# A change to a kernel

A Trainium2 kernel in Tile. Each change is traced through the code before it is run; then its result is given, and at the end why.

## The inputs

From the reference program:

~~~python
D_MODEL = 1024
BATCH = 1
SEQ = 1024
DEPTH = 1
CHUNK = 64
N_META = 16
EPS = 1e-6
ATT_HEADS = 8
ATT_KV_HEADS = 2
ATT_HEAD_DIM = 64
WINDOW = 128
WINDOW_CHUNKS = WINDOW // CHUNK
GLA_HEADS = 4
GLA_DK = 64
GLA_DV = 128
GLA_GATE_RANK = 16
GLA_GATE_TEMP = 16.0
D_FF = 2816
ATT_Q = ATT_HEADS * ATT_HEAD_DIM
ATT_KV = ATT_KV_HEADS * ATT_HEAD_DIM
GLA_QK = GLA_HEADS * GLA_DK
GLA_V = GLA_HEADS * GLA_DV
SPLITS = (ATT_Q, ATT_KV, ATT_KV, GLA_QK, GLA_QK, GLA_V, GLA_V, GLA_GATE_RANK, D_MODEL, D_MODEL)
D_IN = ATT_Q + 2 * ATT_KV + 2 * GLA_QK + 2 * GLA_V + GLA_GATE_RANK + 2 * D_MODEL
kernel_name = "hybrid_swa_sink_alibi_gla_macaron_meta"
_drawn_inputs = setup_inputs
def setup_inputs(seed: int = 0) -> dict:
    key = jax.random.key(seed)
    ks = jax.random.split(key, 24)
    f32 = jnp.float32
    def nrm(k, shape, scale):
        return jax.random.normal(k, shape, f32) * scale
    def gain(k, shape):
        return 1.0 + 0.02 * jax.random.normal(k, shape, f32)
    return {
        "x": nrm(ks[0], (BATCH, SEQ, D_MODEL), 1.0),
        "meta_tokens": nrm(ks[1], (N_META, D_MODEL), 1.0),
        "ffn1_norm": gain(ks[2], (DEPTH, D_MODEL)),
        "ffn1_w_gate": nrm(ks[3], (DEPTH, D_MODEL, D_FF), D_MODEL ** -0.5),
        "ffn1_w_up": nrm(ks[4], (DEPTH, D_MODEL, D_FF), D_MODEL ** -0.5),
        "ffn1_w_down": nrm(ks[5], (DEPTH, D_FF, D_MODEL), D_FF ** -0.5),
        "mix_norm": gain(ks[6], (DEPTH, D_MODEL)),
        "w_in": nrm(ks[7], (DEPTH, D_MODEL, D_IN), D_MODEL ** -0.5),
        "gla_gate_w": nrm(ks[8], (DEPTH, GLA_GATE_RANK, GLA_QK), GLA_GATE_RANK ** -0.5),
        "gla_gate_b": nrm(ks[9], (DEPTH, GLA_QK), 0.1),
        "gla_out_norm": gain(ks[10], (DEPTH, GLA_DV)),
        "att_sinks": nrm(ks[11], (DEPTH, ATT_HEADS), 1.0),
        "w_branch_att": nrm(ks[12], (DEPTH, ATT_Q, D_MODEL), ATT_Q ** -0.5),
        "w_branch_gla": nrm(ks[13], (DEPTH, GLA_V, D_MODEL), GLA_V ** -0.5),
        "w_out": nrm(ks[14], (DEPTH, D_MODEL, D_MODEL), D_MODEL ** -0.5),
        "ffn2_norm": gain(ks[15], (DEPTH, D_MODEL)),
        "ffn2_w_gate": nrm(ks[16], (DEPTH, D_MODEL, D_FF), D_MODEL ** -0.5),
        "ffn2_w_up": nrm(ks[17], (DEPTH, D_MODEL, D_FF), D_MODEL ** -0.5),
        "ffn2_w_down": nrm(ks[18], (DEPTH, D_FF, D_MODEL), D_FF ** -0.5),
        "final_norm": gain(ks[19], (D_MODEL,)),
    }
def setup_inputs(seed=0):
    import zlib
    import numpy as np
    out = dict(_drawn_inputs(seed))
    spreads = {}
    factors = {'ffn1_norm': 5.711,
     'mix_norm': 4.098,
     'gla_gate_b': 3.993,
     'gla_out_norm': 8.0,
     'att_sinks': 64.0,
     'ffn2_norm': 20.742,
     'final_norm': 8.045}
    for name, (base, spread) in spreads.items():
        noise = np.random.default_rng([zlib.crc32(name.encode()), seed]).standard_normal(out[name].shape)
        drawn = base * np.exp(spread * noise) if base else spread * noise
        out[name] = __import__('jax').numpy.asarray(drawn.astype(out[name].dtype))
    for name, factor in factors.items():
        out[name] = (out[name] * factor).astype(out[name].dtype)
    return out
~~~

## The kernel

This version passes the check below. Parts that the changes do not touch are left out, as marked.

~~~python
from contextlib import ExitStack
import concourse.bass as bass
import concourse.tile as tile
from concourse import mybir
from concourse.masks import make_identity
from concourse._compat import with_exitstack
F32 = mybir.dt.float32
F32R = mybir.dt.float32r
BF16 = mybir.dt.bfloat16
U32 = mybir.dt.uint32
I32 = mybir.dt.int32
AF = mybir.ActivationFunctionType
ALU = mybir.AluOpType
PSUM = bass.MemoryType.PSUM
P = 128
D = 1024
KT = D // P
# ... lines 18 to 33 left out
):
# ... lines 35 to 44 left out
        return psp.tile([P, 512], F32, tag="ps", name=name)
# ... lines 46 to 71 left out
    def mm(ps, wh, wl, xh, xl, between=()):
        n = len(wh)
        for k in range(n):
            if k < len(between):
                between[k]()
            nc.tensor.matmul(ps, wh[k], xh[k], start=(k == 0), stop=False)
            nc.tensor.matmul(ps, wh[k], xl[k], start=False, stop=False)
            nc.tensor.matmul(ps, wl[k], xh[k], start=False, stop=(k == n - 1))
# ... lines 80 to 82 left out
    class Weights:
        def __init__(self, ws, rs):
            self.ws, self.rs, self.i, self.j = ws, rs, 0, 0
        def raw(self, views, eng=None):
            pool = self.rs[self.j % len(self.rs)]
            self.j += 1
            raw = pool.tile([P, 1024], F32, tag="raw", name="raw")
            for rows, dst, src in views:
                (eng or nc.sync).dma_start(out=dst(raw[rows, :]), in_=src)
            return raw
        def cut(self, raw, cols=1024, eng=None, pinned=False):
# ... lines 94 to 103 left out
    ALLROWS = slice(0, P)
    def cols_view(w, c0, m=P, k=KT):
# ... lines 106 to 109 left out
    def ktiles(hl, m=P, k=KT):
# ... lines 111 to 113 left out
    NAMES = [n for _, _, n in PRODUCTS]
    WHERE = ((0, 0), (0, 0), (0, 1), (4, 1), (4, 1), (0, 1), (4, 0))
    WB = 512
# ... lines 117 to 120 left out
        return r_main.tile([P, 1024], F32, tag="raw", name="raw")
# ... lines 122 to 129 left out
    class Seven:
# ... lines 131 to 157 left out
        def plain_raw(self, views, raw=None):
            raw = raw or raw_tile()
            for rows, dst, src in views:
                nc.sync.dma_start(out=dst(raw[rows, :]), in_=src)
            return raw
        def plain_cut(self, raw, eng=None, whole=True):
            hi, lo = self.ring_tile("whi"), self.ring_tile("wlo")
            def cut(at, n):
                nc.scalar.copy(hi[:, at:at + n], raw[:, at:at + n])
                (eng or nc.vector).tensor_sub(lo[:, at:at + n], raw[:, at:at + n], hi[:, at:at + n].bitcast(F32))
            if not whole:
                return (hi, lo), [lambda at=at: cut(at, WB) for at in (0, WB)]
            cut(0, 2 * WB)
            return hi, lo
        def plain_weights(self, views, raw=None):
            return self.plain_cut(self.plain_raw(views, raw))
# ... lines 174 to 186 left out
        def token_sums(self, ub, between):
# ... lines 188 to 192 left out
            def cut(n, k, src):
                self.tops[n][k] = self.halves(self.operand(False, "tt"), src[k])
            for n, bs in (("T2", b22), ("T1", b11)):
                for k in range(4):
                    cut(n, k, bs)
                    between(n, k)
            def fourth(ks):
                for k in ks:
                    nc.vector.tensor_sub(b21[k], b21[k], b22[k])
                    cut("T4", k, b21)
            self.pending += [lambda k=k: cut("T3", k, b12) for k in range(4)] + [lambda k=k: fourth((k, k + 1)) for k in (0, 2)]
# ... lines 204 to 228 left out
        def pump(self):
            free = not self.pending
            if self.pending:
                self.pending.pop(0)()
# ... lines 233 to 235 left out
        def gate_up(self, f):
            raws = []
            for w in (self.wg, self.wu):
                raws.append(raw_tile() if f % 2 else self.ext_tile())
                nc.sync.dma_start(out=raws[-1].rearrange("p (k m) -> p k m", k=KT),
# ... lines 241 to 278 left out
        def inner_sums(self, bs):
# ... lines 280 to 296 left out
            def cut(n):
# ... lines 298 to 301 left out
            self.pending += [lambda k=k: sums(k) for k in range(2)] + [lambda n=n: cut(n) for n in ("T2", "T1", "T3", "T4")]
# ... lines 303 to 325 left out
        def inner_product(self, i, w, ps, first):
            h = WB // 2
            for k, (xh, xl) in enumerate(self.inner[PRODUCTS[i][2]]):
                wh, wl = w[:, k * P:k * P + P], w[:, h + k * P:h + k * P + P]
                for at, (y, z) in enumerate(((wh, xh), (wh, xl), (wl, xh))):
                    nc.tensor.matmul(ps, y, z, start=(first and k == 0 and at == 0), stop=(at == 2 and k == 1), skip_group_check=True)
        def two_features(self, f):
# ... lines 333 to 351 left out
            cut = self.inner_weights(gs[0].a["A12"], a12)
            h0, h1 = slice(0, q), slice(q, 2 * q)
            def inner(i):
# ... lines 355 to 358 left out
                self.inner_product(i, cut(i), ps[k], first)
# ... lines 360 to 374 left out
            def between():
                pump()
                if steps:
                    steps.pop(0)()
# ... lines 379 to 425 left out
        def down(self, h_src):
            self.h = [[None] * 2 for _ in range(KT)]
            AHEAD, LATE = 2, 4
            self.ts, old, coming = {}, [(m, c) for m in range(KT) for c in range(2)], []
# ... lines 430 to 436 left out
            for step in range(2 * NG):
                half = step % 2
                last = step == 2 * NG - 1
                for i, (r, c) in enumerate(WHERE):
# ... lines 441 to 450 left out
                    w = made.pop(0)
# ... lines 452 to 464 left out
                    if step and i in (1, 4):
                        if step > 1:
                            m, c, x = coming.pop(0)
                            nc.vector.tensor_add(self.h[m][c], self.h[m][c], x)
                        if old and not last:
                            m, c = old.pop(0)
# ... lines 471 to 484 left out
    class Group:
# ... lines 486 to 497 left out
        def product(self, i, w, ts, cols, which, turn):
# ... lines 499 to 503 left out
            for k, (x, c) in enumerate(zip(ts[PRODUCTS[i][2]], cols)):
                wh, wl = w[:, c:c + P], w[:, WB + c:WB + c + P]
                xh, xl = x if isinstance(x, tuple) else (x[:, 0:n], x[:, n:])
                for at, (y, z) in enumerate(((wh, xh), (wh, xl), (wl, xh))):
# ... lines 508 to 533 left out
    extra = [ffn1.operand(False, "rawx", F32)[:, 0:1024] for _ in range(2)]
# ... lines 535 to 542 left out
    def warm(n):
        for _ in range(n):
# ... lines 545 to 551 left out
    head_raws = [raw_tile() for _ in range(2)]
# ... lines 553 to 567 left out
    x_dram = dram.tile([2, KT, P, N1], F32, name="x_dram")
    CH = ((0, 0, 256), (0, 256, 264), (1, 0, 256), (1, 256, 264))
    ub = [[None] * KT, [None] * KT]
    B = [[None] * KT, [None] * KT]
    def square_x(t, w=P, eng=None):
        sqx = tmp.tile([P, 2 * TW], BF16, tag="t", name="sqx")[0:w, 0:D]
        a, to = xt[t][0:w, :], xs[0:w, t:t + 1]
# ... lines 575 to 579 left out
    def turn_x(q, m):
        c, c0, n = CH[q]
        sl = slice(m * P, (m + 1) * P)
# ... lines 583 to 594 left out
    def first_put(q, m, ps):
        c, c0, n = CH[q]
        if c0 == 0:
            ub[0][m], B[0][m] = ffn1.block("ub"), ffn1.operand(True, "tb")
        g, cols = vec[:, G1 + m:G1 + m + 1], slice(c0, c0 + n)
        hi, lo = B[0][m][:, cols], B[0][m][:, N1 + c0:N1 + c0 + n]
        nc.scalar.activation(hi, ps, AF.Copy, scale=g)
        nc.vector.scalar_tensor_tensor(lo, ps, g, hi.bitcast(F32), op0=ALU.mult, op1=ALU.subtract)
# ... lines 603 to 611 left out
        c, c0, n = CH[q]
        if c0 == 0:
            ub[1][m], B[1][m] = ffn1.block("ub"), ffn1.operand(False, "tb")
        raw = s_pool.tile([P, WB], F32, tag="s", name="xr")[:, 0:n]
# ... lines 616 to 627 left out
        c, c0, n = CH[q]
# ... lines 629 to 637 left out
        c, c0, n = CH[q]
# ... lines 639 to 647 left out
    def head_products(q, ws, hooks, both=False):
        c, c0, n = CH[q]
        pss = [bank(x)[:, 0:n] for x in ("pg", "pu")]
        at = 0
        for i, k in [(i, k) for k in range(KT) for i in range(2)] if both else [(i, k) for i in range(2) for k in range(KT)]:
# ... lines 653 to 655 left out
            wh, wl = [w[:, k * P:(k + 1) * P] for w in ws[i]]
            xh, xl = B[c][k][:, c0:c0 + n], B[c][k][:, N1 + c0:N1 + c0 + n]
            nc.tensor.matmul(pss[i], wh, xh, start=(k == 0), stop=False)
            nc.tensor.matmul(pss[i], wh, xl, start=False, stop=False)
            nc.tensor.matmul(pss[i], wl, xh, start=False, stop=(k == KT - 1))
        return pss
    def empty(f, q, pss):
        c, c0, n = CH[q]
# ... lines 664 to 667 left out
        c, c0, n = CH[q]
# ... lines 669 to 688 left out
    def cut(f, i, eng=None):
        return lambda: heads[f].append(ffn1.plain_cut(head_raws[2 * f + i], eng))
    def later():
        while behind:
            behind.pop(0)()
# ... lines 694 to 705 left out
    def emptied(f, q):
        return lambda: empty(f, q, done.pop((f, q)))
    def out_of(f, q):
        def go():
            rest = head_out(f, q, done.pop((f, q), None))
# ... lines 711 to 713 left out
    turned = [turn_x(0, m) for m in range(KT)]
    keeps = []
    for m in range(KT):
        keeps.append(first_put(0, m, turned[m]))
# ... lines 718 to 720 left out
    hooks = {
        (0, 0): {6: [cut(1, 0)], 9: keeps, 12: [do(square_x, 1, eng=v), cut(1, 1)]},
# ... lines 723 to 727 left out
        (1, 1): {4: [do(spread, 1)], 5: [emptied(0, 1)], 7: [do(spread, 2), do(spread, 3)],
                 **{8 + m: [put(2, m)] for m in range(KT)}},
        (2, 0): {2: [emptied(1, 1)], 3: [out_of(0, 0)], **{4 + m: [put(3, m)] for m in range(KT)}, 13: [out_of(1, 0)]},
# ... lines 731 to 753 left out
    def between(n, k):
        if (n, k) in (("T2", 1), ("T2", 3), ("T1", 2), ("T1", 3)):
            ends.pop(0)()
# ... lines 757 to 766 left out
    wo_dram = {x: dram.tile([4, P, 1024], F32, name=f"wo{x}") for _, x, _ in MIXED}
    FIRST = [NF - LAST + f for f in range(LAST)] + [0]
    gu_dram = {f: {x: dram.tile([P, 1024], F32, name=f"gu{f}{x}") for _, x, _ in MIXED} for f in FIRST}
# ... lines 770 to 813 left out
    class Spare:
# ... lines 815 to 819 left out
        def turn(self, free):
            self.now += 1
            for x in self.lanes:
                if x.job is None and self.jobs and x.at <= self.now:
                    what, of = self.jobs.pop(0)
# ... lines 825 to 845 left out
    sqs = [ffn1.operand(True, "sqs", F32) for _ in range(3)]
# ... lines 847 to 849 left out
    u_hi = [atile(f"uh{m}", F32R, act) for m in range(KT)]
    u_lo = [atile(f"ul{m}", F32R, act) for m in range(KT)]
# ... lines 852 to 856 left out
    h_dram = dram.tile([KT, P, S], F32, name="h_dram")
# ... lines 858 to 882 left out
    def scaled(m, c):
        u = ub[m][c]
        nc.vector.scalar_tensor_tensor(u, u, vec[:, GM + m:GM + m + 1], accs[c], op0=ALU.mult, op1=ALU.mult)
        for to, at, n in ((c * 512, 0, 512), (S + 8 * c, 512, NM // 2)):
            hi, lo = u_hi[m][:, to:to + n], u_lo[m][:, to:to + n]
# ... lines 888 to 898 left out
    for c in range(2):
        if c:
            more_sqs = [ffn1.operand(True, "sq2", F32) for _ in range(2)]
            sq2 += [x[:, i * N1:(i + 1) * N1] for x in more_sqs for i in range(2)]
        for m in range(KT):
# ... lines 904 to 920 left out
            if c == 0:
                if m:
                    add_square(0, m)
                if m in (1, 3):
                    hw[m // 2] = ktiles(wt.cut(raws[m // 2], eng=nc.gpsimd))
# ... lines 926 to 939 left out
        return singles[(bank_turn[0] - 1) // 2 % 2].tile([P, 512], F32, tag="ps", name=name)
    CH_T = [(0, 512), (512, 256), (768, 272)]
# ... lines 942 to 949 left out
    def run_late():
        while late:
            late.pop(0)()
    def ev_keep(dst, scale=None):
        def evac(ps, c0, n):
# ... lines 955 to 957 left out
        return evac
    def ev_tok(i):
        def evac(ps, c0, n):
# ... lines 961 to 974 left out
        return evac
    plain_evac = [ev_keep(gk_dram[0]), ev_keep(gk_dram[1]), ev_keep(gq_dram[0], 0.125), ev_keep(gq_dram[1], 0.125),
                  ev_keep(gr_dram[0])]
    def together(pairs, hooks=()):
        pss = [(i, c0, n, bank("pj")) for i, (c0, n) in pairs]
        for k in range(KT):
            if k in hooks:
                hooks[k]()
            for i, c0, n, ps in pss:
                wh, wl = [w[k] for w in hw[i]]
                xh, xl = u_hi[k][:, c0:c0 + n], u_lo[k][:, c0:c0 + n]
                nc.tensor.matmul(ps[:, 0:n], wh, xh, start=(k == 0), stop=False)
                nc.tensor.matmul(ps[:, 0:n], wh, xl, start=False, stop=False)
                nc.tensor.matmul(ps[:, 0:n], wl, xh, start=False, stop=(k == KT - 1))
        for i, c0, n, ps in pss:
            plain_evac[i](ps, c0, n)
    GR = 2 * NM
    def low_weights():
        raw = wt.raw(cols_view(w_in, C_GL, NM))
        w2 = w_main.tile([P, 1024], F32R, tag="w", name="w2", align_bytes=128)[:, 0:KT * 2 * NM].rearrange("p (k m) -> p k m", k=KT)
        rv = raw[:, 0:KT * NM].rearrange("p (k m) -> p k m", k=KT)
# ... lines 996 to 998 left out
    def low_rank(w2):
        for c0, n in CH_T:
            ps = bank("pj")
            for k in range(KT):
                nc.tensor.matmul(ps[0:2 * NM, 0:n], w2[:, k, :], u_hi[k][:, c0:c0 + n], start=(k == 0), stop=False)
                nc.tensor.matmul(ps[0:2 * NM, 0:n], w2[:, k, :], u_lo[k][:, c0:c0 + n], start=False, stop=(k == KT - 1))
# ... lines 1005 to 1008 left out
    def second_scales():
        for m in range(1, KT):
            add_square(1, m)
        dgs[1] = scales_of_half(1, bank("tot"))
    together([(0, CH_T[0]), (1, CH_T[0])], {k: (lambda k=k: scaled(k, 0)) for k in range(3, KT)})
    hw[2] = ktiles(wt.cut(raws[2]))
    together([(2, CH_T[0])], {4: second_scales})
    hw[3] = ktiles(wt.cut(raws[3]))
    together([(3, CH_T[0])], {4: lambda: scales_to_rows(1, (bank("rep"), bank("rep")), dgs[1])})
    for m in range(KT):
        scaled(m, 1)
    together([(i, ch) for i in range(2) for ch in CH_T[1:]])
    hw[4] = ktiles(wt.cut(wt.raw(plain_views[4])))
# ... lines 1022 to 1034 left out
    for k in range(4):
        nc.sync.dma_start(out=b12_dram[k, 0], in_=u_hi[k][:, 512:S].bitcast(F32))
        nc.sync.dma_start(out=b12_dram[k, 1], in_=u_lo[k][:, 512:S].bitcast(F32))
# ... lines 1038 to 1047 left out
    def halves_of(m, c):
        return u_hi[m][:, c * 512:(c + 1) * 512], u_lo[m][:, c * 512:(c + 1) * 512]
# ... lines 1050 to 1058 left out
    def q_views(i):
        return [(ALLROWS, lambda r, g=g: r.rearrange("p (k g d) -> p k g d", k=KT, g=2)[:, :, g, :], wq[:, :, g, i, :]) for g in range(2)]
# ... lines 1061 to 1067 left out
    def gate_out(m, i, c, x):
# ... lines 1069 to 1071 left out
        if m < KT:
# ... lines 1073 to 1091 left out
        ps = bank("z")[:, 0:n]
        nc.tensor.matmul(ps, gw[:, p * P:(p + 1) * P], glow[0:3 * GR, c0:c0 + n], start=True, stop=True)
        nc.scalar.activation(e, ps, AF.Abs, bias=bg)
        nc.vector.tensor_scalar(b, ps, bg, 0.0, op0=ALU.add, op1=ALU.min)
        yield
        nc.scalar.activation(e, e, AF.Exp, scale=-1.0)
        yield
        nc.scalar.activation(e, e, AF.Ln, bias=1.0)
        yield
        w = min(n, P)
        for a in range(0, n, w):
            nc.vector.tensor_tensor_scan(b[:, a:a + w], b[:, a:a + w], e[:, a:a + w], 0.0, op0=ALU.add, op1=ALU.subtract)
        if n == NM:
            nc.vector.tensor_scalar(e, b, -1.0, b[:, n - 1:n], op0=ALU.mult, op1=ALU.add)
            yield
            nc.scalar.activation(e, e, AF.Exp, scale=1.0 / 16.0)
            yield
            nc.vector.tensor_mul(e, k, e)
            nc.sync.dma_start(out=km_dram[p], in_=e)
            return
        q, d, f = [g8.block(x) for x in ("q", "d", "f")]
        nc.sync.dma_start(out=q, in_=gq_dram[p, :, c0:c0 + n])
        by = lambda t: t.rearrange("p (a b) -> p a b", b=P)
        at = lambda i: by(b)[:, :, i:i + 1].to_broadcast([P, n // P, P])
        nc.vector.tensor_tensor(by(d), at(P - 1), by(b), op=ALU.subtract)
        nc.vector.tensor_tensor(by(f), by(b), at(63), op=ALU.subtract)
        yield
        def out(x, src):
            nc.sync.dma_start(out=scaled_dram[x][p, :, c0:c0 + n], in_=src)
        nc.scalar.activation(e, b, AF.Exp, scale=1.0 / 16.0)
        nc.scalar.activation(d, d, AF.Exp, scale=1.0 / 16.0)
        nc.vector.tensor_copy(dec[p][:, c0 // P:(c0 + n) // P, :], by(e)[:, :, P - 1:P])
        yield
        nc.vector.tensor_mul(e, q, e)
        out("qi", e)
        nc.vector.tensor_mul(d, k, d)
        out("kd", d)
        nc.scalar.activation(b, f, AF.Exp, scale=1.0 / 16.0)
        nc.scalar.activation(f, f, AF.Exp, scale=-1.0 / 16.0)
        yield
        nc.vector.tensor_mul(q, q, b)
        out("qm", q)
        nc.vector.tensor_mul(k, k, f)
        out("km", k)
    pieces = [[(p, *CH_FR[0])] if c == 0 else [(p, *CH_FR[1]), (p, S, NM)] for p in range(2) for c in range(2)]
    AHEAD, cols = 2, [k * P for k in range(4)]
    g8.ring = [w_main] * 6
    group, follow = gate_weights(-4), gate_weights(-2)
    made = [group.weights(i) for i in range(AHEAD)]
    group.sums(nc.vector)
    manual = tc.manual_schedule(engines={nc.scalar.engine, nc.vector.engine, nc.tensor.engine})
    manual.__enter__()
    def load_q(i, c, x):
        nc.sync.dma_start(out=x, in_=q_dram[i, :, c * 512:(c + 1) * 512])
        return x
    later_parts = Spare([6], [Lane(ttile)], 2, 2)
    first_w = []
    for m in range(-4, 16, 2):
        if m == 14:
            wt.ws = [w_main]
            first_raws = [wt.raw(cols_view(w_in, c)) for c in (C_AK, C_AV)]
        if m == 10:
            later_parts.rest()
            q_raws = [load_q(i, 0, ttile("qr")) for i in range(4)]
        others = [decay(*x) for x in pieces.pop(0)] if m >= KT else []
        xs = {}
        for i in range(7):
            j = i + AHEAD
            if j < 7:
                made.append(group.weights(j))
            elif follow:
                made.append(follow.weights(j - 7))
                if j == 8:
                    follow.sums(nc.vector)
            gate_evac(m, i, group.product(i, made.pop(0), g8.tops, cols, 0, m), xs)
            if m == 14 and i > 4:
                first_w.append(wt.cut(first_raws[i - 5]))
            if m < KT:
                later_parts.turn(True)
            for o in others:
                next(o, None)
        group, follow = follow, gate_weights(m + 4) if m + 4 < 16 else None
    manual.__exit__(None, None, None)
# ... lines 1175 to 1189 stand in the diff
    right = ExitStack()
    qp = right.enter_context(tc.tile_pool(name="qp", bufs=1, side="right", reuse_waits="tile"))
    mix, att = ExitStack(), ExitStack()
    g_pool = mix.enter_context(tc.tile_pool(name="gp", bufs=3))
    ap_ = att.enter_context(tc.tile_pool(name="att", bufs=1, reuse_waits="tile"))
    MB = 18
    KB = P + MB
    W = 3 * 64 + MB
    qs = [qp.tile([P, 16, 256], F32R, tag="qs", name=f"qs{g}", bufs=2, align_bytes=128) for g in range(2)]
    kh = [ap_.tile([P, 8 * KB], F32R, name=f"kh{g}") for g in range(2)]
    kl = ap_.tile([P, 8 * KB], F32R, name="kl")
    vcat = ap_.tile([P, 8 * KB], F32, name="vcat")
    vz = [ap_.tile([P, 3, 7 * 64], F32R, name=f"vz{i}") for i in range(3)]
    bias = ap_.tile([P, 8, W], F32, name="bias")
    def blocks(t):
        return t.rearrange("p (a b) -> p a b", b=KB)
    zero = sml.tile([P, 64], F32, tag="zero", name="zero", bufs=1)
    nc.gpsimd.memset(zero, 0.0)
    for t in (kh[0], kh[1], kl, vcat):
        nc.gpsimd.tensor_copy(blocks(t)[:, :, NM:MB], zero[:, 0:8 * (MB - NM)].rearrange("p (a b) -> p a b", b=MB - NM))
    for t in vz:
        nc.gpsimd.tensor_copy(t[:, :, 320:384], zero.unsqueeze(1).to_broadcast([P, 3, 64]))
    def build_bias():
        sink = sml.tile([P, 8], F32, tag="sink", name="sink", bufs=1)
        nc.gpsimd.dma_start(out=sink, in_=att_sinks.rearrange("o h -> (o h)").partition_broadcast(P))
        for par in range(2):
            ndi = ap_.tile([P, 512], I32, tag="pt", name="ndi", bufs=6)[:, 0:W]
            nd = ap_.tile([P, 512], F32, tag="pt", name="nd", bufs=6)[:, 0:W]
            nb = P if par == 0 else 64
            nc.gpsimd.memset(ndi[:, nb:nb + MB], 0)
            nc.gpsimd.iota(ndi[:, 0:nb], pattern=[[-1, nb]], base=P, channel_multiplier=1)
            nc.gpsimd.iota(ndi[:, nb + MB:W], pattern=[[-1, W - MB - nb]], base=P - nb, channel_multiplier=1)
            nc.gpsimd.tensor_copy(nd, ndi)
            for c0, n in ((0, nb), (nb + MB, W - MB - nb)):
                nc.gpsimd.tensor_scalar(nd[64:P, c0:c0 + n], nd[64:P, c0:c0 + n], -64.0, None, op0=ALU.add)
            pos = ap_.tile([P, 512], F32, tag="pt", name="pos", bufs=6)[:, 0:W]
            nc.gpsimd.tensor_scalar(pos, nd, 0.0, 2.0, op0=ALU.max, op1=ALU.mult)
            nc.gpsimd.tensor_sub(nd, pos, nd)
            for ga in range(4):
                for hh in range(2):
                    hd, rows = 2 * ga + hh, slice(hh * 64, hh * 64 + 64)
                    b = bias[rows, par * 4 + ga, :]
                    nc.gpsimd.tensor_scalar(b, nd[rows, :], -8.0 * 2.0 ** -(hd + 1), None, op0=ALU.mult)
                    nc.gpsimd.tensor_scalar(b[:, nb + NM:nb + NM + 1], sink[rows, hd:hd + 1], 8.0, None, op0=ALU.mult)
                    nc.gpsimd.memset(b[:, nb + NM + 1:nb + MB], NEG)
    build_bias()
    def ev_k(ps, c0, n):
        fr, p0 = min(n, S - c0) // P, c0 // P
        parts = [(lambda t, p: blocks(t)[p, p0:p0 + fr, MB:KB], lambda p: ps[p, 0:fr * P].rearrange("p (a b) -> p a b", b=P))]
        if c0 + n == T:
            parts.append((lambda t, p: blocks(t)[p, :, 0:NM], lambda p: ps[p, n - NM:n].unsqueeze(1).to_broadcast([p.stop - p.start, 8, NM])))
        lo_, hi_ = slice(0, 64), slice(64, P)
        for dst, src in parts:
            for g, own, other in ((0, lo_, hi_), (1, hi_, lo_)):
                nc.scalar.copy(dst(kh[g], own), src(own))
                nc.scalar.copy(dst(kh[g], other), src(own))
                nc.vector.tensor_sub(dst(kl, own), src(own), dst(kh[g], own).bitcast(F32))
    def ev_v(ps, c0, n):
        fr, p0 = min(n, S - c0) // P, c0 // P
# ... lines 1249 to 1267 stand in the diff
    def values(j):
        b = j * KB
        ps = bank("vt")
        nc.tensor.transpose(ps[:, 0:P], vcat[:, b + MB:b + KB], ident)
        nc.tensor.transpose(ps[0:64 + MB, P:2 * P], vcat[:, b:b + MB + 64], ident)
        last = j == 7
        if not last:
            nc.tensor.transpose(ps[0:64 + MB, 2 * P:3 * P], vcat[:, b + MB + 64:b + KB + MB], ident)
        v = vz[j % 3]
        ne = 1 if last else 2
        def dst(rows, k, n, b0, step):
            return v.rearrange("p k (b d) -> p k b d", d=64)[rows, k:k + n, b0:b0 + step + 1:step, :]
        for rows, k, n in ((slice(0, P), 0, 1), (slice(0, 64 + MB), 1, ne)):
            src = ps[rows, k * P:(k + n) * P].rearrange("p (k b d) -> p k b d", b=2, d=64)
            nc.scalar.copy(dst(rows, k, n, 0, 3), src)
            nc.scalar.copy(dst(rows, k, n, 4, 2), src)
            nc.vector.tensor_sub(dst(rows, k, n, 1, 1), src, dst(rows, k, n, 0, 3).bitcast(F32))
    class Att:
        pass
    def scores(c):
        s = Att()
        j, par = c // 2, c % 2
        if c == 0:
            off, w = 0, 64 + MB
        elif c == 1:
            off, w = 0, KB
        else:
            off, w = ((j - 1) * KB + MB, W) if par == 0 else ((j - 1) * KB + MB + 64, W)
        s.w, s.c = w, c
        mx = sml.tile([P, 4], F32, tag="mx", name="mx")
        sm = sml.tile([P, 4], F32, tag="sm", name="sm")
        s.p = ap_.tile([P, 4, W], F32, tag="p", name="p", bufs=2)
        ps = [bank("sp"), bank("sp")]
        for n, (a, g) in enumerate([(a, g) for a in range(2) for g in range(2)] * 2):
            q = qs[g][:, c, a * P:(a + 1) * P]
            o = ps[g][:, a * 256:a * 256 + w]
            if n < 4:
                nc.tensor.matmul(o, q, kh[g][:, off:off + w], start=(a == 0), stop=False, skip_group_check=True)
            else:
                own = slice(g * 64, g * 64 + 64)
                nc.tensor.matmul(o, q[own], kl[own, off:off + w], start=False, stop=True, skip_group_check=True)
        for g in range(2):
            for a in range(2):
                ga = 2 * g + a
                nc.vector.tensor_tensor_reduce(
                    s.p[:, ga, 0:w], ps[g][:, a * 256:a * 256 + w], bias[:, par * 4 + ga, W - w:W], 1.0, -3.0e38,
                    op0=ALU.add, op1=ALU.max, accum_out=mx[:, ga:ga + 1])
        nc.vector.tensor_scalar(mx, mx, -0.125, None, op0=ALU.mult)
        for ga in range(4):
            s.last = nc.scalar.activation(s.p[:, ga, 0:w], s.p[:, ga, 0:w], AF.Exp, bias=mx[:, ga:ga + 1], scale=0.125, accum_out=sm[:, ga:ga + 1])
        nc.vector.reciprocal(sm, sm)
        for ga in range(4):
            nc.vector.tensor_scalar(s.p[:, ga, 0:w], s.p[:, ga, 0:w], sm[:, ga:ga + 1], None, op0=ALU.mult)
        return s
    def turn(s):
        c = s.c
        j, par = c // 2, c % 2
        if par == 0:
            kinds = ([(0, P, j - 1, 0)] if c else []) + [(s.w - 64 - MB, 64 + MB, j, 1)]
        else:
            kinds = ([(0, 64 + MB, j - 1, 2)] if c > 1 else [(0, MB, 0, 1)]) + [(s.w - P, P, j, 0)]
        s.parts = []
        for off, k, vj, vk in kinds:
            ps = bank("tp")
            for ga in range(4):
                nc.tensor.transpose(ps[0:k, ga * P:(ga + 1) * P], s.p[:, ga, off:off + k], ident)
            hi = ap_.tile([P, 512], F32R, tag="pt", name="pth", bufs=6)[0:k, :]
            lo = ap_.tile([P, 512], F32R, tag="pt", name="ptl", bufs=6)[0:k, :]
            split(hi, lo, ps[0:k, :])
            s.parts.append((hi, lo, vz[vj % 3][0:k, vk, :]))
    def attend(s):
        c = s.c
        po = bank("po")
        for g in range(2):
            ops = []
            for hi, lo, v in s.parts:
                cols = slice(g * 256, g * 256 + 256)
                ops += [(v[:, g * P:(g + 1) * P], hi[:, cols]), (v[:, 256 + g * 64:384 + g * 64], lo[:, cols])]
            for n, (a, b) in enumerate(ops):
                nc.tensor.matmul(po[:, g * 256:(g + 1) * 256], a, b, start=(n == 0), stop=(n == len(ops) - 1))
        t, u = ttile("t"), ttile("u")
        groups = ((0, slice(0, 64), slice(64, P)), (1, slice(64, P), slice(0, 64)))
        for g, own, other in groups:
            cols = slice(g * 256, g * 256 + 256)
            nc.scalar.copy(qs[0][own, c, :], po[own, cols])
            nc.scalar.copy(t[own, 0:256], po[other, cols])
        for g, own, other in groups:
            cols = slice(g * 256, g * 256 + 256)
            nc.vector.tensor_sub(u[own, 0:256], po[own, cols], qs[0][own, c, :].bitcast(F32))
        nc.vector.tensor_add(qs[1][:, c, :], u[:, 0:256], t[:, 0:256])
    slots = []
    for i in range(4):
        us = project_units(cols_view(w_in, C_GV + i * P), CH_T, ev_tok(i))
        slots += [us[0:1], us[1:3]]
    for i in range(1, 4):
        slots += [[u] for u in project_units(cols_view(w_in, C_GR + i * P), CH_FR, ev_keep(gr_dram[i]))]
    class Frames:
        def __init__(self, v):
            self.v = v
        def __getitem__(self, i):
            return self.v[:, i[1].start // 64:i[1].stop // 64, :]
    def branch_weights(state, views, k=4):
        raw = wt.raw(views)
        state["w"] = ktiles(wt.cut(raw, pinned=True), 2 * P, k)
    def branch_units(views, y, m0, load, evac, k=4, state=None):
        state = {} if state is None else state
        def unit(m, c0, n):
            if "w" not in state:
                state["w"] = ktiles(wt.cut(wt.raw(views)), 2 * P, k)
            wh, wl = state["w"]
            l = load(m0 + m, c0, n)
            ps = bank("br")
            mm(ps[:, 0:n], [t[:, m * P:(m + 1) * P] for t in wh], [t[:, m * P:(m + 1) * P] for t in wl],
               [t[:, c0:c0 + n] for t in y[0]], [t[:, c0:c0 + n] for t in y[1]])
            evac(ps, m0 + m, c0, n, l)
        return [lambda m=m, c=c: unit(m, *c) for c in CH_FR for m in range(2)]
    def load_a(m, c0, n):
        g = g_pool.tile([P, 512], F32, tag="g", name="ga")
        nc.sync.dma_start(out=g[:, 0:n], in_=gates[m, :, c0:c0 + n])
        return g[:, 0:n]
    def ev_a(ps, m, c0, n, g):
        nc.vector.tensor_mul(g, ps[:, 0:n], g)
        nc.sync.dma_start(out=gates[m, :, c0:c0 + n], in_=g)
    ya = [[Frames(q[:, :, i * 64:i * 64 + 64]) for i in range(4)] for q in qs]
    fill = []
    for m0 in range(0, KT, 2):
        views = [(slice(g * 64, g * 64 + 64), lambda r: r.rearrange("p (k m) -> p k m", k=4),
                  w_branch_att[g * 256:(g + 1) * 256, m0 * P:(m0 + 2) * P].rearrange("(i d) m -> d i m", d=64)) for g in range(2)]
        fill.append(branch_units(views, ya, m0, load_a, ev_a))
    fill = fill[0][0:2] + fill[1][0:2] + fill[0][2:4] + fill[1][2:4] + fill[2] + fill[3]
    slots += [[fill.pop(0), fill.pop(0)] for _ in range(2)]
    cur = scores(0)
# ... lines 1400 to 1405 stand in the diff
        if c < 15:
            nxt = scores(c + 1)
# ... lines 1408 to 1415 stand in the diff
            u()
        attend(cur)
        cur = nxt
    run_late()
    att.close()
    ybs = ExitStack()
    yb_pool = ybs.enter_context(tc.tile_pool(name="yb", bufs=8))
    gla = ExitStack()
    gp = gla.enter_context(tc.tile_pool(name="gla", bufs=2))
    def gtile(name, dt=F32):
        return gp.tile([P, T], dt, tag="b", name=name)
    ins = {}
    for p in range(2):
        for x, src in (("km", scaled_dram["km"][p]), ("qm", scaled_dram["qm"][p]), ("kd", scaled_dram["kd"][p]),
                       ("v", gv_dram[2 * p]), ("qi", scaled_dram["qi"][p]), ("w", gv_dram[2 * p + 1])):
            ins[x, p] = atile(f"g{x}{p}")
            nc.sync.dma_start(out=ins[x, p][:, 0:S], in_=src)
            if x == "kd":
                nc.sync.dma_start(out=ins[x, p][:, S:T], in_=km_dram[p])
    gvm = [gp.tile([NM, P], F32, name=f"gvm{i}", bufs=1) for i in range(4)]
    for i in range(4):
        nc.sync.dma_start(out=gvm[i], in_=gvm_dram[i])
    tri = gp.tile([P, P], F32, name="tri", bufs=1)
    nc.gpsimd.memset(tri, 1.0)
    nc.gpsimd.affine_select(out=tri, in_=tri, pattern=[[1, P]], compare_op=ALU.is_ge, fill=0.0, base=0, channel_multiplier=-1)
    attb = [[[gp.tile([P, P], F32, name=f"attb{p}{k}{i}", bufs=1) for i in range(2)] for k in range(2)] for p in range(2)]
    for t in [t for a in attb for b in a for t in b]:
        nc.gpsimd.memset(t, 0.0)
    ssq = gp.tile([P, 2, 8, 2], F32, name="ssq", bufs=1)
    yb = [[yb_pool.tile([P, S], F32R, tag="yb", name=f"yb{hl}{i}", align_bytes=128) for i in range(4)] for hl in "hl"]
    def by_pair(t, c0=0, n=P):
        return t[:, 0:S].rearrange("p (a b) -> p a b", b=P)[:, :, c0:c0 + n]
    class Gla:
        def __init__(self, p):
            self.p = p
            self.k, self.q, self.qi, self.kd = [ins[x, p] for x in ("km", "qm", "qi", "kd")]
            self.v = [ins["v", p], ins["w", p]]
            self.dec = dec[p]
        def begin(self):
            p, d = self.p, self.kd
            self.kt = gtile(f"kt{p}")
            pm = bank("km")
            nc.tensor.transpose(pm[0:NM, 0:P], d[:, S:T], ident)
            km = gp.tile([NM, P], F32, tag="km", name="km", bufs=2)
            nc.vector.tensor_copy(km, pm[0:NM, 0:P])
            for c0, n in CH_FR:
                pt = bank("kt")
                for i in range(4):
                    nc.tensor.transpose(pt[:, i * P:(i + 1) * P], d[:, c0 + i * P:c0 + (i + 1) * P], ident)
                nc.scalar.copy(self.kt[:, c0:c0 + n], pt)
            self.km = km
            self.o = [atile(f"o{2 * p + i}") for i in range(2)]
        def state(self):
            p, km = self.p, self.km
            self.st = gp.tile([P, P], F32, tag="st", name="st", bufs=4)
            kv_ps = bank("kv")
            for i in range(2):
                nc.tensor.matmul(kv_ps[i * 64:i * 64 + 64, 0:P], km[:, i * 64:i * 64 + 64], gvm[2 * p + i], start=True, stop=True)
            nc.vector.tensor_copy(self.st, kv_ps[:, 0:P])
        def products(self, j):
            c = j * P
            for i in range(2):
                rows = slice(i * 64, i * 64 + 64)
                ps = bank("at")
                nc.tensor.matmul(ps[:, 0:P], self.k[rows, c:c + P], self.q[rows, c:c + P], start=True, stop=True)
                nc.vector.copy_predicated(attb[self.p][j % 2][i], tri.bitcast(U32), ps[:, 0:P])
        def step(self, j):
            p, c = self.p, j * P
            pos = [bank("go")[:, 0:P] for _ in range(2)]
            for i in range(2):
                nc.tensor.matmul(pos[i], attb[p][j % 2][i], self.v[i][:, c:c + P], start=True, stop=False, skip_group_check=True)
            for i in range(2):
                rows = slice(i * 64, i * 64 + 64)
                nc.tensor.matmul(pos[i], self.qi[rows, c:c + P], self.st[rows, :], start=False, stop=True, skip_group_check=True)
            for i in range(2):
                po = pos[i]
                sq = gp.tile([P, P], F32, tag="sq", name="sq", bufs=2)
                nc.scalar.activation(sq[:, 0:P], po, AF.Square, accum_out=ssq[:, p, j, i:i + 1])
                nc.vector.tensor_copy(self.o[i][:, c:c + P], po)
            if j < 7:
# ... lines 1496 to 1501 left out
        def end(self, c):
            pairs = slice(4 * c, 4 * c + 4)
# ... lines 1504 to 1509 left out
    def out_gate(i, chunks):
        for c0, n in chunks:
# ... lines 1512 to 1525 left out
    for _ in range(4):
        fill.pop(0)()
    for g in heads:
        g.state()
    for j in range(8):
# ... lines 1531 to 1533 left out
        if j % 2 == 0 and len(fill) > 4:
            fill.pop(0)()
# ... lines 1536 to 1541 left out
    gla_views = [cols_view(w_branch_gla, m0 * P, 2 * P, 4) for m0 in range(0, KT, 2)]
    gla_states = [{} for _ in gla_views]
# ... lines 1544 to 1546 left out
    while fill:
        fill.pop(0)()
# ... lines 1549 to 1553 left out
    HALF = 512
# ... lines 1555 to 1558 left out
    h2_dram = dram.tile([2, KT, P, HALF], F32, name="h2_dram")
# ... lines 1560 to 1590 left out
    units = [branch_units(v, yb, 2 * i, load_b, ev_b, state=x) for i, (v, x) in enumerate(zip(gla_views, gla_states))]
# ... lines 1592 to 1601 left out
        ps = bank("tot")
# ... lines 1603 to 1618 left out
    ub = [[None] * KT, [None] * KT]
# ... lines 1620 to 1626 left out
    def finished(c, m, ps=None):
# ... lines 1628 to 1642 left out
        to = {"T1": "B11", "T3": "B12", "T2": "B22", "T4": "B21"}[name]
# ... lines 1644 to 1662 left out
    def first_tops(ks):
        for k in ks:
            rescale(k, 0)
        xs = [ffn2.operand(True, "tb") for _ in ks]
        for k, x in zip(ks, xs):
            tops["B11" if k < 4 else "B21"][k % 4] = x
            nc.scalar.copy(x[:, 0:HALF], ub[0][k])
        for k, x in zip(ks, xs):
# ... lines 1671 to 1685 left out
    for n, (i, k) in enumerate(steps):
        kind, _, name = STEPS[i]
        loads[n + AHEAD]()
        fresh = kind not in banks
        if fresh:
            banks[kind] = [bank(f"p{kind}") for _ in range(4)]
        w, x = cut_w.pop((i, k)), wtop[name, k]
        for j in range(4):
            wh, wl = w[:, j * P:(j + 1) * P], w[:, WB + j * P:WB + (j + 1) * P]
            for at, (y, z) in enumerate(((wh, x[:, 0:HALF]), (wh, x[:, HALF:2 * HALF]), (wl, x[:, 0:HALF]))):
# ... lines 1696 to 1699 left out
        while waiting and (i, k) in ((1, 0), (2, 0)):
            waiting.pop(0)()
# ... lines 1702 to 1732 left out
    def head_product(j, i, ps, first, between={}):
# ... lines 1734 to 1736 left out
        w = head_w.pop((j, i))
        for k, x in enumerate(tops[PRODUCTS[i][2]]):
            wh, wl, xh, xl = w[:, k * P:(k + 1) * P], w[:, WB + k * P:WB + (k + 1) * P], x[:, 0:HALF], x[:, HALF:]
            for at, (y, z) in enumerate(((wh, xh), (wh, xl), (wl, xh))):
# ... lines 1741 to 1744 left out
        return singles[1].tile([P, 512], F32, tag="ps", name=name)
# ... lines 1746 to 1749 left out
        hb.append(singles[0].tile([P, 512], F32, tag="ps", name="pb"))
# ... lines 1751 to 1755 left out
    for j in NH:
        ps = other_bank("pa")
        head_product(j, 1, ps, True, {0: lambda: scales_spread(accs[1], state["dg"])} if j == 0 else {})
        if j == 0:
            for m in range(4, KT):
# ... lines 1761 to 1772 left out
        ps = other_bank("pe")
# ... lines 1774 to 1785 left out
        ps = other_bank("pd")
# ... lines 1787 to 1820 left out
    def turned(t):
# ... lines 1822 to 1829 left out
    def products(t, half):
        c, at = t // 4, (t % 4) * P
        ps = bank("pd")
        for f in range(LAST):
            xh, xl = [mids[LAST * c + f][:, o + at:o + at + P] for o in (0, HALF)]
            wh, wl = [y[:, half * 512:half * 512 + 512] for y in ws[f]]
            nc.tensor.matmul(ps, xh, wh, start=(f == 0), stop=False)
            nc.tensor.matmul(ps, xh, wl, start=False, stop=False)
            nc.tensor.matmul(ps, xl, wh, start=False, stop=(f == LAST - 1))
# ... lines 1839 to 1842 left out
        for half, ps in enumerate(pss):
# ... lines 1844 to 1861 left out
    for t in (4, 5, 6, 7, 0, 1, 2, 3):
        if xt is None:
            pss = [products(t, half) for half in range(2)]
            xt = turned(t)
        else:
            xt = turned(t)
# ... lines 1868 to 1889 left out
~~~

## The check

Each version is built for the chip and then run in the instruction-level simulator with its race detector on. The run must end, and the outputs must be finite and agree with the reference within bounds. A version can fail by a data race, a semaphore race, a deadlock, NaN or inf, wrong values, a read of memory that it has not written, or a refusal by the build. The simulator fills memory that was never written with NaN and refuses most reads of bytes that still belong to an earlier tile. Tile gives a tile its slot at its first write; tiles of one tag take their slots in the order in which the code first writes them, while other ready work may be reordered; a deadlock over slots is found when the kernel is built.

## Change 1, to the kernel above

~~~diff
--- before.py
+++ after.py
@@ -1175,15 +1175,14 @@
     g7.close()
     r1.close()
     wt.ws = [w_main]
-    def project_units(views, chunks, evac, raw=None, cut=None, k0=0):
+    def project_units(views, chunks, evac, raw=None, cut=None):
         state = {}
         def unit(c0, n):
             if "w" not in state:
                 state["w"] = ktiles(cut or wt.cut(raw or wt.raw(views)))
             wh, wl = state["w"]
             ps = bank("pj")
-            turned = [[x[(k + k0) % KT] for k in range(KT)] for x in (wh, wl, u_hi, u_lo)]
-            mm(ps[:, 0:n], *turned[0:2], *[[t[:, c0:c0 + n] for t in x] for x in turned[2:4]])
+            mm(ps[:, 0:n], wh, wl, [t[:, c0:c0 + n] for t in u_hi], [t[:, c0:c0 + n] for t in u_lo])
             run_late()
             evac(ps, c0, n)
         return [lambda c=c: unit(*c) for c in chunks]
@@ -1249,19 +1248,20 @@
         nc.vector.tensor_copy(blocks(vcat)[:, p0:p0 + fr, MB:KB], ps[:, 0:fr * P].rearrange("p (a b) -> p a b", b=P))
         if c0 + n == T:
             nc.vector.tensor_copy(blocks(vcat)[:, :, 0:NM], ps[:, n - NM:n].unsqueeze(1).to_broadcast([P, 8, NM]))
-    def put_q(i, c, raw):
-        for g, own, other in ((0, slice(0, 64), slice(64, P)), (1, slice(64, P), slice(0, 64))):
+    def put_q(i, c, raw, groups=(0, 1)):
+        for g in groups:
+            own, other = slice(g * 64, g * 64 + 64), slice(64 - g * 64, P - g * 64)
             ch = slice(c * 8, c * 8 + 8)
             hi, src = qs[g][own, ch, i * 64:i * 64 + 64], raw[own, :].rearrange("p (a b) -> p a b", b=64)
             nc.scalar.copy(hi, src)
             nc.vector.tensor_sub(qs[g][other, ch, i * 64:i * 64 + 64], src, hi.bitcast(F32))
-    firsts = [project_units(None, [CH_T[0], CH_T[2], CH_T[1]], e, cut=w, k0=4) for e, w in zip((ev_k, ev_v), first_w)]
+    firsts = [project_units(None, [CH_T[0], CH_T[2], CH_T[1]], e, cut=w) for e, w in zip((ev_k, ev_v), first_w)]
     for k in range(4):
         for i, x in enumerate(halves_of(k, 1)):
             nc.sync.dma_start(out=x.bitcast(F32), in_=b12_dram[k, i])
+    firsts[0][0]()
     for i in range(4):
         put_q(i, 0, q_raws[i])
-    firsts[0][0]()
     firsts[1][0]()
     firsts[0][1]()
     firsts[1][1]()
@@ -1400,6 +1400,7 @@
     for u in (firsts[0][2], firsts[1][2]):
         u()
     values(0)
+    q_late = []
     for c in range(16):
         nxt = None
         turn(cur)
@@ -1408,8 +1409,10 @@
         if c < 4:
             q_raws.append(load_q(c, 1, g_pool.tile([P, 512], F32, tag="g", name="qr")))
         if 0 < c < 5:
+            q_late += [(c - 1, 1, q_raws[3 + c], (g,)) for g in range(2)]
+        for _ in range(min(len(q_late), 2 if c in (3, 4) else 1)):
             with tc.issue_after(nxt.last.ins):
-                put_q(c - 1, 1, q_raws[3 + c])
+                put_q(*q_late.pop(0))
         if c % 2 == 0 and c < 14:
             values(c // 2 + 1)
         for u in slots[c]:
~~~

### Trace

1. Hunks in order.
 - `project_units`: parameter `k0` and the rotated lists go; `mm` gets `wh, wl` and the column slices of `u_hi, u_lo` directly. Bank `pj` is unchanged.
 - `put_q`: gains `groups=(0, 1)`, with `own` and `other` computed from `g`. Touches `qs[0]`, `qs[1]` and the raw tile.
 - `firsts`: `k0=4` goes.
 - `firsts[0][0]()` moves ahead of the four `put_q(i, 0, ...)` calls. Touches `pj`, `kh`, `kl`.
 - `q_late = []` is added before the loop over `c`.
 - The second-half `put_q` calls are split by group and queued. Touches `g_pool` tag `g` (3 bufs), `qs` chunks 8 to 15, and the `issue_after` edges.

2. `mm` without rotation. `mm` takes `n = len(wh)` and reads `wh[k], xh[k], xl[k], wl[k]`. Is `wh` a sequence of eight? The old text read `x[(k + k0) % KT]` for k in 0..7 from it, `together` reads `w[k] for w in hw[i]`, and `branch_units` iterates `for t in wh`. The `ktiles` body is left out, but its signature has `k=KT`, so `n` is 8. `u_hi` and `u_lo` are lists over `range(KT)`, and each slice is `t[:, c0:c0 + n]`.
 The first matmul is `start=(k == 0)` and the last is `stop=(k == n - 1)` on the `wl` product, so `pj` still gets 24 matmuls with one start. The weights and activations share index k before and after, so the sum has the same terms in another order. An fp32 accumulation in another order moves only rounding.

3. Does starting at k=0 read something not yet restored? The reload writes `halves_of(k, 1)`, that is columns 512:1024 of k = 0..3. `firsts[0][0]` has chunk `CH_T[0] = (0, 512)`, disjoint from the reload. `firsts[0][1]` has `(768, 272)`, columns 768:1040, and `firsts[0][2]` has `(512, 256)`. Both follow the reload in code, so Tile records DMA write, then PE read, on those tiles. The rotation had only put the reloaded k later in the chain, which lets the PE wait later. No operand becomes stale.

4. `put_q` slices. For g=0: `own = slice(0, 64)`, `other = slice(64, 128)`. For g=1: `own = slice(64, 128)`, `other = slice(0, 0 + 64)`, since `P - 64 = 64`. These equal the removed tuples. The vector subtraction reads `src` and `hi` both on `own`, so its two SBUF inputs start in one quadrant; the Vector page's hang condition needs two different ones. The output lies on `other`, the same instruction form as before. With the default `groups`, both halves are written for i = 0..3, chunks 0..7, columns `i * 64` to `i * 64 + 64`.

5. Move of `firsts[0][0]()`. Its operands are `first_w[0]`, cut at m=14, and `u_hi/u_lo` columns 0:512, all written earlier in code. `ev_k(ps, 0, 512)` gives fr=4, p0=0 and writes `kh` and `kl`, whose tiles are separate from `qs`. `ev_k` was defined above, so the name exists.
 Could the move close a slot cycle? `q_raws[0..3]` hold four `ttile` slots until `put_q`. The unit's visible code takes only a `pj` bank, and no weight slot, because `cut=w` is supplied. `put_q` takes no `pj` bank. Neither waits on the other: the scalar copies of `ev_k` wait for the PE, and the PE waits for `first_w` and an older bank, none of which needs `put_q`.
 One line is unseen: `run_late()` now drains `late` before `put_q`; what `late` holds at that point lies in omitted code. The printed lines give no cause for a stall.

6. `q_late` by hand. Call item (i, g).
 - c=0: load index 4; the queue is empty, so `min(0, 1)` gives no call.
 - c=1: load index 5; add (0,0),(0,1) from `q_raws[4]`; one pop, (0,0).
 - c=2: load index 6; add (1,0),(1,1) from `q_raws[5]`; one pop, (0,1).
 - c=3: load index 7; add (2,0),(2,1) from `q_raws[6]`; two pops, (1,0),(1,1).
 - c=4: no load; add (3,0),(3,1) from `q_raws[7]`; two pops, (2,0),(2,1).
 - c=5: one pop, (3,0). c=6: one pop, (3,1). From c=7 the queue is empty.
 The index `q_raws[3 + c]` exists each time. The `range` bound is evaluated once and never exceeds the queue length.

7. Are chunks 8..15 complete before their first read? `scores(8)` is created at c=7 as `scores(c + 1)`, and reads `qs[g][:, 8, ...]` on all 128 partitions and four `i * 64` column blocks. The last write is at c=6, so all eight items precede it in code, with both `own` and `other` rows filled. The margin shrank from c=4 to c=6 and is still one trip. Tile's tracked read-after-write dependency makes the matmul wait.

8. Overlap with `attend`. `attend(cur)` at c=5 and c=6 writes `qs[0][own, c, :]` and `qs[1][:, c, :]`, chunks 5 and 6. `put_q` writes chunks 8..15. The bytes are disjoint, so no value is lost. `scores(7)` at c=6 reads chunk 7 only.

9. Slots of tag `g`, three. Raws 4, 5, 6 are first written at c=0, 1, 2. At c=3 raw 7 needs a slot, and the load stands before that trip's puts. Who frees it? Raw 4's last reader is (0,1), popped at c=2, before the load. So raw 7 takes raw 4's slot while 5 and 6 remain live: exactly three. Had the c=2 pop been missing, the c=3 load would have waited on a later put, but it is there.
 Raw 5 ends at c=3, raw 6 at c=4, raw 7 at c=6. The next printed users are `load_a` tiles. `slots` has 8 entries from `ev_tok` and 6 from `ev_keep`, so `fill` begins at c=14, after raw 7 is released. The body of `ev_tok` is left out; the printed lines show no `g` tile in it.

10. `issue_after(nxt.last.ins)`. At c=1..6, `c < 15` holds, so `nxt` is an `Att` and `s.last` is the fourth Exp. The edge goes from that Exp to the scalar copy in `put_q`. Can the Exp depend on that copy? `scores(c + 1)`, at most `scores(7)`, reads chunks up to 7, and it stands earlier in code. No cycle. At c=3 and c=4 two blocks hang on the same instruction, which only orders more copies behind it. The vector subtractions follow by data dependency on `hi`.

11. Weighing. No new tile, engine form or PSUM access appears; the instruction set is the same, reordered. The riskiest new access is raw 7's load into raw 4's slot at c=3, closed by the c=2 pop of (0,1) in `for _ in range(min(len(q_late), 2 if c in (3, 4) else 1))`. Next is the read of chunk 8 at c=7, closed by the pop at c=6. What remains open is the content of `late` and the body of `ev_tok`. The forecast is that the version passes.

Verdict before the run: it passes the check (chance of passing: 88 in 100).

### Result

The version passed the check.

## Why change 1 passed

A near version read memory that it had not written, or went out of bounds:

~~~text
RuntimeError: Attempt to read data for sbuf tensor qs1_11304 (id: 1216) accessed memory that's potentially conflicting with
  - x_11131 (line 143, id: 1194)
~~~

From that version to this one:

~~~diff
--- before.py
+++ after.py
@@ -1411,5 +1411,5 @@
         if 0 < c < 5:
             q_late += [(c - 1, 1, q_raws[3 + c], (g,)) for g in range(2)]
-        for _ in range(min(len(q_late), 2 if c == 3 else 1)):
+        for _ in range(min(len(q_late), 2 if c in (3, 4) else 1)):
             with tc.issue_after(nxt.last.ins):
                 put_q(*q_late.pop(0))
~~~

The order that could most easily break is between the last deferred `put_q` and `scores(8)`, issued at c=7 by `nxt = scores(c + 1)`. It reads `qs[g][:, 8, ...]`, whose second 128 columns include the block of i=3.

Two items are added at each of c=1 to 4. With `2 if c in (3, 4) else 1`, the queue holds 1, 2, 2, 2, 1, 0 items after c=1 to 6. Item (3,1) is therefore put at c=6, one trip before the read.

The near version pops two only at c=3. Its queue holds 1, 2, 2, 3, 2, 1 items after c=1 to 6, so (3,1) is put at c=7, after `scores(8)` in the code. That item fills columns 192 to 255 of `qs[1]`, chunks 8 to 15: `hi` on `own`, the difference on `other`. Its message names a read of `qs1`, the tile missing that item, against `x_11131`. The bytes likely still belonged to that earlier tile. The message names neither the reading instruction nor the chunk.

The deciding rule, that the simulator refuses most reads of bytes still belonging to an earlier tile, comes from the stated check and the message. Tile can order a read after a write only if the write stands first in the code. The kernel before the change put every i by c=4.

On a chip. No chip run of this version is shown, and a pass in the simulator leaves that open.

The trace in hindsight. The forecast was right. Steps 6 and 7 decided it: the hand count of `q_late` ends with (3,1) at c=6, and `scores(8)` comes at c=7. A recount gives the same pops. Step 11 ranked the load of raw 7 as riskiest and the chunk 8 read second; the near run shows that the second was the tight one. Step 5 left the content of `late` open, and step 9 the body of `ev_tok`; both rested on left-out lines. The pass shows that neither causes a fault in this version under the simulator.

To carry over. When writes are moved into a queue drained over loop trips, count the queue after every trip and check that the last item is popped, in code order, before the first call that reads its bytes.
